# Two transformer blocks with windowed attention, product-key experts and gated FFN

A Trainium2 kernel in Tile, and a series of changes to it. Each change is traced through the code, then its result is given.

The kernel runs two blocks over 512 tokens held as four tiles of 128, with the residual stream in `hres`. Most projections split each F32 operand into a high and a low F32R part, `wload` and `split_psum` making the pairs on ScalarE and VectorE, and `mm3` adds three products in PSUM. The expert layer picks 16 experts per head with `top16`; token tile 0 gathers expert rows by the indices in `ix`, while tiles 1 to 3 use dense blocks weighted by a gate matrix stored in `wdr`. The generators `park_blocks` and `gather_steps` are advanced by `spread` to interleave that work with the selection. Semaphores come from the accesses in traced order, and a tile's slot is handed on when its last reader is done.

## The inputs

The reference program's inputs, by name, type and shape:

~~~text
x: float32 [1, 512, 1024]
ln_mix_g: float32 [1, 1024]
w_in: float32 [1, 1024, 3840]
b_in: float32 [1, 3840]
attn_sinks: float32 [1, 16]
w_attn_up: float32 [1, 1024, 1024]
w_pool_grp: float32 [1, 4, 128, 128]
pool_scale: float32 [1, 512]
w_pool_up: float32 [1, 512, 1024]
w_o: float32 [1, 1024, 1024]
ln_ffn_g: float32 [1, 1024]
w_query: float32 [1, 1024, 2048]
sub_keys: float32 [1, 8, 2, 128, 128]
u_experts: float32 [1, 16384, 1024]
v_experts: float32 [1, 16384, 1024]
ln_final_g: float32 [1024]
positions_2: int32 [1, 512]
pre_mix_norm_2: float32 [1, 1024]
w_in_2: float32 [1, 1024, 2560]
sgu_ln_gain_2: float32 [1, 512]
sgu_ln_bias_2: float32 [1, 512]
sgu_w_spatial_2: float32 [1, 8, 128, 128]
sgu_b_spatial_2: float32 [1, 8, 128]
attn_out_norm_2: float32 [1, 512]
sgu_out_norm_2: float32 [1, 512]
w_out_2: float32 [1, 1024, 1024]
post_mix_norm_2: float32 [1, 1024]
pre_ffn_norm_2: float32 [1, 1024]
w_gate_2: float32 [1, 1024, 2816]
w_up_2: float32 [1, 1024, 2816]
w_down_2: float32 [1, 2816, 1024]
post_ffn_norm_2: float32 [1, 1024]
~~~

## The kernel

This version passes the check below. Parts that the changes do not touch are left out, as marked.

~~~python
from contextlib import ExitStack
import numpy as np
import concourse.bass as bass
import concourse.tile as tile
from concourse import mybir
from concourse._compat import with_exitstack
F32 = mybir.dt.float32
F32R = mybir.dt.float32r
BF16 = mybir.dt.bfloat16
I32 = mybir.dt.int32
U32 = mybir.dt.uint32
AF = mybir.ActivationFunctionType
OP = mybir.AluOpType
AX = mybir.AxisListType
PSUM = bass.MemoryType.PSUM
S = 512
D = 1024
NT = S // 128
ND = D // 128
NEG = -1e30
NPARK = 68
NLEAD = 3
INV_FREQ = [1.0, 0.1939227432012558, 0.03760603070259094, 0.007292664609849453,
            0.0014142135623842478, 0.00027424818836152554, 5.3182957344688475e-05, 1.0313385246263351e-05]
TWO_PI = [6.28125, 0.0019378662109375, -2.562999725341797e-06, 3.968374517882012e-09]
PI_LO = 3.1415925
def row_bcast(ap, n):
    return bass.AP(tensor=ap.tensor, offset=ap.offset, ap=[[0, 128], [1, n]])
@with_exitstack
def body(ctx: ExitStack, tc: tile.TileContext, A: dict, out: bass.AP):
    nc = tc.nc
    V, SC, PE, GP, SY = nc.vector, nc.scalar, nc.tensor, nc.gpsimd, nc.sync
    const = ctx.enter_context(tc.tile_pool(name="const", bufs=1, reuse_waits="tile"))
    sm = ctx.enter_context(tc.tile_pool(name="sm", bufs=8, reuse_waits="tile"))
    ident = const.tile([128, 128], F32, name="ident")
    b_in = const.tile([128, 30], F32, name="b_in")
    pool_scale = const.tile([128, 4], F32, name="pool_scale")
    eps = const.tile([128, 2], F32, name="eps")
    V.memset(eps[:, 0:1], 1e-5)
    V.memset(eps[:, 1:2], 1e-6)
    def sqrt_ahead(after):
        w = sm.tile([128, 1], F32, name="warm", bufs=1)
        SC.activation(w, after, AF.Square)
        SC.activation(w, w, AF.Sqrt)
    sqrt_ahead(eps[:, 0:1])
    gn = ctx.enter_context(tc.tile_pool(name="gn", bufs=2, reuse_waits="tile"))
    def gain(name):
        g = gn.tile([128, D], F32, name="gain", tag="gain")
        SY.dma_start(g, row_bcast(A[name], D))
        return g
    def f(ap):
        return ap.bitcast(F32)
    def rstd_newton(var, which):
        w = sm.tile([128, 4], F32, name="nw")
        x, y, a, r = [w[:, k:k + 1] for k in range(4)]
        V.tensor_scalar(x, var, (1e-5, 1e-6)[which], None, op0=OP.add)
        V.tensor_scalar(a.bitcast(U32), x.bitcast(U32), 1, None, op0=OP.logical_shift_right)
        V.tensor_scalar(y.bitcast(U32), a.bitcast(U32), -1.0, 1597463007.0, op0=OP.mult, op1=OP.add)
        for c in (-3.0, -12.0, -768.0):
            V.scalar_tensor_tensor(a, x, y, y, op0=OP.mult, op1=OP.mult)
            V.scalar_tensor_tensor(y, a, c, y, op0=OP.add, op1=OP.mult)
        V.tensor_scalar(r, y, -1.0 / 8192.0, None, op0=OP.mult)
        return r
    def rstd_of(ss, n, which):
        sd = sm.tile([128, 1], F32, name="sd")
        SC.activation(sd, ss, AF.Sqrt, bias=eps[:, which:which + 1], scale=1.0 / n)
        r = sm.tile([128, 1], F32, name="rs")
        V.reciprocal(r, sd)
        return r
    def sumsq(junk_pool, x, n, scale=1.0):
        junk = junk_pool.tile([128, n], BF16, name="junk", tag="junk", bufs=1)
        ss = sm.tile([128, 1], F32, name="ss")
        SC.activation(junk, x, AF.Square, scale=scale, accum_out=ss)
        return ss
    def split_psum(ps, hi, lo, scale=None):
        if scale is None:
            SC.activation(hi, ps, AF.Copy)
            V.tensor_tensor(lo, ps, f(hi), op=OP.subtract)
        else:
            SC.activation(hi, ps, AF.Copy, scale=scale)
            V.scalar_tensor_tensor(lo, ps, scale, f(hi), op0=OP.mult, op1=OP.subtract)
    wps = []
    def wload(src, shape):
        pool = wps[-1]
        raw = pool.tile(shape, F32, name="wraw", tag="wraw", bufs=3)
        SY.dma_start(raw, src)
        hi = pool.tile(shape, F32R, name="whi", tag="whi")
        SC.activation(hi, raw, AF.Copy)
        lo = pool.tile(shape, F32R, name="wlo", tag="wlo")
        V.tensor_tensor(lo, raw, f(hi), op=OP.subtract)
        return hi, lo
    def mm3(ps, ah, al, bh, bl, start, stop):
        PE.matmul(ps, lhsT=ah, rhs=bh, start=start, stop=False)
        PE.matmul(ps, lhsT=ah, rhs=bl, start=False, stop=False)
        PE.matmul(ps, lhsT=al, rhs=bh, start=False, stop=stop)
    def to_feature(pst, xs_of, hi, lo, tiles=range(NT), nd=ND):
        for t in tiles:
            xs = xs_of(t)
            sl = slice(t * 128, (t + 1) * 128)
            for c in range(nd // 4):
                ps = pst.tile([128, 4, 128], F32, name="tr", tag="tr")
                for k in range(4):
                    d = 4 * c + k
                    PE.transpose(ps[:, k, :], xs[:, d * 128:(d + 1) * 128], ident)
                split_psum(ps, hi[:, 4 * c:4 * c + 4, sl], lo[:, 4 * c:4 * c + 4, sl])
    def fm_block(ps, wh, wl, xh, xl, nk):
        for k in range(nk):
            mm3(ps, wh[:, k, :], wl[:, k, :], xh[:, k, :], xl[:, k, :], k == 0, k == nk - 1)
    def halves(mm_pool, srcs, xh, xl, fill, parts=(0, 1)):
        ws = [wload(src, [128, ND, 128]) for src in srcs]
        pss = [mm_pool.tile([128, S], F32, name="mm", tag="mm") for _ in srcs]
        for part in parts:
            sl = slice(part * 256, part * 256 + 256)
            if part == parts[1]:
                fill()
            for (wh, wl), ps in zip(ws, pss):
                fm_block(ps[:, sl], wh, wl, xh[:, :, sl], xl[:, :, sl], ND)
        return pss
    def whole(x):
        return lambda k, sl: x[:, k, sl]
    def token_major(pools, wname, cols, nk, xh, xl, sink, lead=1, group=2, order=range(NT)):
        for n, c in enumerate(cols):
            pss = {t: p.tile([128, 512], F32, name="mm", tag="mm") for t, p in zip(order, pools)}
            kp0 = 0
            while kp0 < nk // 2:
                size = lead if n == 0 and kp0 == 0 else 1
                if kp0 + group >= nk // 2:
                    size = group
                kps = range(kp0, min(kp0 + size, nk // 2))
                ws = {kp: wload(A[wname][c, kp], [128, 2, 512]) for kp in kps}
                for t in order:
                    sl = slice(t * 128, (t + 1) * 128)
                    for kp in kps:
                        wh, wl = ws[kp]
                        for kk in range(2):
                            k = 2 * kp + kk
                            mm3(pss[t], xh(k, sl), xl(k, sl), wh[:, kk, :], wl[:, kk, :],
                                k == 0, k == nk - 1)
                    if kps[-1] == nk // 2 - 1:
                        sink(c, t, pss[t])
                kp0 = kps[-1] + 1
    with ExitStack() as st:
        wps.append(st.enter_context(tc.tile_pool(name="wpa", bufs=3, reuse_waits="tile")))
        ft = st.enter_context(tc.tile_pool(name="ft", bufs=2, reuse_waits="tile"))
        zq = st.enter_context(tc.tile_pool(name="zq", bufs=1, reuse_waits="tile"))
        sgp = st.enter_context(tc.tile_pool(name="sgp", bufs=1, reuse_waits="tile"))
        pmm = st.enter_context(tc.tile_pool(name="pmm", bufs=3, space=PSUM, reuse_waits="tile"))
        pst = st.enter_context(tc.tile_pool(name="pst", bufs=2, space=PSUM, reuse_waits="tile"))
        xh = ft.tile([128, ND, S], F32R, name="xh", tag="fh")
        xl = ft.tile([128, ND, S], F32R, name="xl", tag="fl")
        poh = zq.tile([128, 4, S], F32R, name="poh")
        pol = zq.tile([128, 4, S], F32R, name="pol")
        first = {}
        with ExitStack() as s1:
            wk = s1.enter_context(tc.tile_pool(name="wkn", bufs=2, reuse_waits="tile"))
            xts = []
            for t in range(NT):
                xt = wk.tile([128, D], F32, name="xt", bufs=4)
# ... lines 159 to 163 left out
            def xs_of(t):
                xt = xts[t]
                r = rstd_of(sumsq(wk, xt, D), D, 0)
                xs = wk.tile([128, D], F32, name="xs")
                V.scalar_tensor_tensor(xs, xt, r, g_mix, op0=OP.mult, op1=OP.mult)
                return xs
# ... lines 170 to 174 left out
        def zblock(blk):
            if blk in first:
                return first.pop(blk)
            wh, wl = wload(A["w_in"][blk], [128, ND, 128])
            ps = pmm.tile([128, S], F32, name="mm", tag="mm")
            fm_block(ps, wh, wl, xh, xl, ND)
            return ps
        with ExitStack() as s1:
            psc = s1.enter_context(tc.tile_pool(name="psc", bufs=1, space=PSUM, reuse_waits="tile"))
            zp = s1.enter_context(tc.tile_pool(name="zp", bufs=1, reuse_waits="tile"))
            mask = zp.tile([128, 256], F32, name="mask")
            SY.dma_start(mask, A["mask_swa"])
            sink = zp.tile([128, 16], F32, name="sink")
            SY.dma_start(sink, row_bcast(A["attn_sinks"], 16))
            recip = zp.tile([128, 4, 16], F32, name="recip")
            SY.dma_start(recip, A["pool_recip"])
            qT = zp.tile([128, 8, S], F32, name="qT")
            kT = zp.tile([128, S], F32, name="kT")
            vT = zp.tile([128, S], F32, name="vT")
            vtok = zp.tile([128, NT, 128], F32, name="vtok")
# ... lines 195 to 201 left out
            tps = pst.tile([128, 4, 128], F32, name="tr", tag="tr")
# ... lines 203 to 205 left out
            with ExitStack() as s2:
                wk = s2.enter_context(tc.tile_pool(name="wkp", bufs=2, reuse_waits="tile"))
                wgr = wk.tile([128, 4, 128], F32, name="wgr", bufs=1)
                SY.dma_start(wgr, A["w_pool_grp"])
                wgh = wk.tile([128, 4, 128], F32R, name="wgh", bufs=1)
                wgl = wk.tile([128, 4, 128], F32R, name="wgl", bufs=1)
                split_psum(wgr, wgh, wgl)
                for j in range(4):
                    ps = zblock(10 + j)
                    p = wk.tile([128, 16 + S], F32, name="pz")
# ... lines 216 to 218 left out
                    for lv in range(j + 1):
                        nx = wk.tile([128, 16 + S], F32, name="pw")
# ... lines 221 to 223 left out
                    ad = wk.tile([128, S], F32, name="pad", bufs=1)
# ... lines 225 to 227 left out
                    ah = wk.tile([128, S], F32R, name="pah", bufs=1)
                    al = wk.tile([128, S], F32R, name="pal", bufs=1)
                    split_psum(ad, ah, al)
                    ps = psc.tile([128, S], F32, name="sc", tag="sc", bufs=2)
                    mm3(ps, wgh[:, j, :], wgl[:, j, :], ah, al, True, True)
                    split_psum(ps, poh[:, j, :], pol[:, j, :], pool_scale[:, j:j + 1])
            att = s1.enter_context(tc.tile_pool(name="att", bufs=2, reuse_waits="tile"))
            oh = ft.tile([128, ND, S], F32R, name="oh", tag="fh")
            ol = ft.tile([128, ND, S], F32R, name="ol", tag="fl")
            for i in range(NT):
                nk = 1 if i == 0 else 2
                k0 = (i + 1 - nk) * 128
                o = att.tile([128, D], F32, name="otok", bufs=1)
                for g in range(2):
                    sl = slice(64 * g, 64 * g + 64)
                    mx = sm.tile([128, 8], F32, name="mx")
                    sb = att.tile([128, 8, 256], F32, name="sb")
                    for h in range(8):
                        if h % 2 == 0:
                            sp2 = psc.tile([128, 2, 256], F32, name="sc", tag="sc", bufs=2)
# ... lines 248 to 254 left out
                    m = sm.tile([128, 8], F32, name="m")
                    V.tensor_tensor(m, mx, sk, op=OP.max)
                    es = sm.tile([128, 8], F32, name="es")
                    V.tensor_tensor(es, sk, m, op=OP.subtract)
                    SC.activation(es, es, AF.Exp)
                    nm = sm.tile([128, 8], F32, name="nm")
                    V.tensor_scalar(nm, m, -1.0, None, op0=OP.mult)
                    sums = sm.tile([128, 8], F32, name="sums")
# ... lines 263 to 267 left out
                    po = psc.tile([128, 8, 64], F32, name="pv", tag="pv")
                    for hp in range(4):
                        tp = pst.tile([128, 4, 128], F32, name="tr", tag="tr")
                        pt = att.tile([128, 4, 128], F32, name="pt")
# ... lines 272 to 288 left out
                for c in range(2):
                    tp = pst.tile([128, 4, 128], F32, name="tr", tag="tr")
# ... lines 291 to 295 left out
            for c in range(8):
                for w in range(2):
                    blk = 14 + 8 * w + c
                    ps = zblock(blk)
                    s_ = sgp.tile([128, S], F32, name=f"sg{w}{c}")
                    SC.activation(s_, ps, AF.Sigmoid, bias=b_in[:, blk:blk + 1])
                    gates.append(s_)
        resid = ctx.enter_context(tc.tile_pool(name="resid", bufs=1, side="right", reuse_waits="tile"))
        hres = resid.tile([128, NT, D], F32, name="hres")
        for t in range(NT):
            SY.dma_start(hres[:, t, :], A["x"][t * 128:(t + 1) * 128, :])
        with ExitStack() as s1:
            pmx = s1.enter_context(tc.tile_pool(name="pmx", bufs=2, space=PSUM, reuse_waits="tile"))
            mh = ft.tile([128, ND, S], F32R, name="mh", tag="fh")
            ml = ft.tile([128, ND, S], F32R, name="ml", tag="fl")
            for c in range(8):
                sg = gates[2 * c:2 * c + 2]
                wh, wl = wload(A["w_attn_up"][c], [128, ND, 128])
                ps = pmm.tile([128, S], F32, name="mm", tag="mm")
# ... lines 315 to 317 left out
                ps = pmm.tile([128, S], F32, name="mm", tag="mm")
# ... lines 319 to 322 left out
            def to_h(c, t, ps):
                sl = slice(c * 512, (c + 1) * 512)
                V.tensor_tensor(hres[:, t, sl], hres[:, t, sl], ps, op=OP.add)
            sqrt_ahead(sg[0][:, 0:1])
            token_major([pmm] * 3 + [pmx], "w_o", range(2), ND, whole(mh), whole(ml), to_h)
    with ExitStack() as st:
        wp = st.enter_context(tc.tile_pool(name="wpb", bufs=4, reuse_waits="tile"))
        wps.append(wp)
        keep = st.enter_context(tc.tile_pool(name="keep", bufs=1, reuse_waits="tile"))
        dram = st.enter_context(tc.tile_pool(name="dram", bufs=1, space=bass.MemoryType.DRAM))
        hp = st.enter_context(tc.tile_pool(name="hp", bufs=4, reuse_waits="tile"))
        gt = st.enter_context(tc.tile_pool(name="gt", bufs=4, reuse_waits="tile"))
        psh = st.enter_context(tc.tile_pool(name="psh", bufs=2, space=PSUM, reuse_waits="tile"))
        TD = S - 128
        TG = 16
        NG = TD // TG
        wdr = dram.tile([NG, 128, 128, TG], F32, name="wdr")
        park = dram.tile([max(NPARK, 1), 128, TD], F32, name="park")
        gff = gain("g_ffn")
        io = keep.tile([128, 128], F32, name="io")
        SY.dma_start(io, row_bcast(A["iota"], 128))
        xtok = keep.tile([128, D], F32, name="xtok")
        ix = keep.tile([128, 128], I32, name="ix")
        gw0 = keep.tile([128, 128], F32, name="gw0")
        xh = keep.tile([128, ND, S], F32R, name="x2h")
        xl = keep.tile([128, ND, S], F32R, name="x2l")
        mix = ExitStack()
        pmm = mix.enter_context(tc.tile_pool(name="pmm2", bufs=2, space=PSUM, reuse_waits="tile"))
        with ExitStack() as s1:
            wk = s1.enter_context(tc.tile_pool(name="wk2", bufs=2, reuse_waits="tile"))
            pst = s1.enter_context(tc.tile_pool(name="pst2", bufs=2, space=PSUM, reuse_waits="tile"))
            def xs_of(t):
                xt = hres[:, t, :]
                r = rstd_of(sumsq(wk, xt, D), D, 0)
                xs = xtok if t == 0 else wk.tile([128, D], F32, name="xs")
                V.scalar_tensor_tensor(xs, xt, r, gff, op0=OP.mult, op1=OP.mult)
                return xs
# ... lines 360 to 362 left out
        def h_block(n):
            uh, ul = wload(A["u_cols"][n], [128, ND, 128])
            ps = psh.tile([128, TD], F32, name="hps", tag="hps")
            fm_block(ps, uh, ul, xh[:, :, 128:], xl[:, :, 128:], ND)
            hg = hp.tile([128, TD], F32, name="hg", tag="hg")
            SC.activation(hg, ps, AF.Gelu)
            return hg
        def park_blocks():
            for n in range(NPARK):
                SY.dma_start(park[n], h_block(NLEAD + n))
                yield
        def gather_steps():
            a = keep.tile([128, 128], F32, name="ga")
            for h in range(8):
                hs = slice(16 * h, 16 * h + 16)
                for s_ in range(16 * h, 16 * h + 16):
                    u = gt.tile([128, D], F32, name="gu", tag="gu")
                    GP.indirect_dma_start(out=u, out_offset=None, in_=A["u_experts"],
                                          in_offset=bass.IndirectOffsetOnAxis(ap=ix[:, s_:s_ + 1], axis=0))
                    V.tensor_tensor_reduce(out=u, in0=u, in1=xtok, scale=1.0, scalar=0.0,
                                           op0=OP.mult, op1=OP.add, accum_out=a[:, s_:s_ + 1])
                    yield
                SC.activation(a[:, hs], a[:, hs], AF.Gelu)
                V.tensor_tensor(a[:, hs], a[:, hs], gw0[:, hs], op=OP.mult)
                for s_ in range(16 * h, 16 * h + 16):
                    v = gt.tile([128, D], F32, name="gv", tag="gu")
                    GP.indirect_dma_start(out=v, out_offset=None, in_=A["v_experts"],
                                          in_offset=bass.IndirectOffsetOnAxis(ap=ix[:, s_:s_ + 1], axis=0))
                    V.scalar_tensor_tensor(hres[:, 0, :], v, a[:, s_:s_ + 1], hres[:, 0, :],
                                           op0=OP.mult, op1=OP.add)
                    yield
        parks = park_blocks()
        gathers = gather_steps()
        def spread(gen, n):
            for _ in range(n):
                next(gen, None)
        with mix as s1:
            rt = s1.enter_context(tc.tile_pool(name="rt", bufs=1, reuse_waits="tile"))
            psc = s1.enter_context(tc.tile_pool(name="psc2", bufs=2, space=PSUM, reuse_waits="tile"))
            psw = s1.enter_context(tc.tile_pool(name="psw", bufs=2, space=PSUM, reuse_waits="tile"))
            sv = rt.tile([128, NT, 16, 16], F32, name="sv")
            si = rt.tile([128, NT, 16, 16], U32, name="si")
            def top16(vals, idx, src, work):
                V.max(vals[:, 0:8], src)
                V.max_index(idx[:, 0:8], vals[:, 0:8], src)
                V.match_replace(work, vals[:, 0:8], src, -3.0e38)
                V.max(vals[:, 8:16], work)
                V.max_index(idx[:, 8:16], vals[:, 8:16], work)
            for hp_ in range(16):
                if hp_ < len(first):
                    ps = first[hp_]
                else:
                    wh, wl = wload(A["w_query"][hp_], [128, ND, 128])
                    ps = pmm.tile([128, S], F32, name="mm", tag="mm")
                    fm_block(ps, wh, wl, xh, xl, ND)
                q2 = rt.tile([128, S], F32, name="q2", bufs=2)
                SC.activation(q2, ps, AF.Copy)
                sk = rt.tile([128, 128], F32, name="sk", bufs=2)
                SY.dma_start(sk, A["sub_keys"][hp_])
                ps = psc.tile([128, NT, 128], F32, name="sc", tag="sc")
                for t in range(NT):
                    PE.matmul(ps[:, t, :], lhsT=q2[:, t * 128:(t + 1) * 128], rhs=sk)
                sc = rt.tile([128, NT, 128], F32, name="rsc", bufs=3)
                SC.activation(sc, ps, AF.Copy)
                if hp_ % 2:
                    spread(parks, 1)
                for t in range(NT):
                    tmp = rt.tile([128, 128], F32, name="rtmp", bufs=2)
                    top16(sv[:, t, hp_, :], si[:, t, hp_, :], sc[:, t, :], tmp)
            for t in range(NT):
                sif = rt.tile([128, 16, 16], BF16, name="sif", bufs=2)
                V.tensor_copy(sif, si[:, t])
                fv = rt.tile([128, 8, 16], F32, name="fv", bufs=2)
                fi = rt.tile([128, 8, 16], U32, name="fi", bufs=2)
                sp_ = sv[:, t].rearrange("p (h w) a -> p h w a", w=2)
                cand = rt.tile([128, 8, 112], F32, name="cand", bufs=2)
                V.tensor_tensor(cand[:, :, 0:64].rearrange("p h (a b) -> p h a b", b=16),
                                sp_[:, :, 0, 0:4, None].to_broadcast([128, 8, 4, 16]),
                                sp_[:, :, 1, None, :].to_broadcast([128, 8, 4, 16]), op=OP.add)
                V.tensor_tensor(cand[:, :, 64:112].rearrange("p h (a b) -> p h a b", b=4),
                                sp_[:, :, 0, 4:16, None].to_broadcast([128, 8, 12, 4]),
                                sp_[:, :, 1, None, 0:4].to_broadcast([128, 8, 12, 4]), op=OP.add)
                for h in range(8):
                    if h % 2:
                        spread(parks, 1)
                    ctmp = rt.tile([128, 112], F32, name="ctmp", bufs=2)
                    top16(fv[:, h, :], fi[:, h, :], cand[:, h, :], ctmp)
                fif = fi.rearrange("p h s -> p (h s)")
                over = rt.tile([128, 128], U32, name="over")
                V.tensor_scalar(over, fif, 64.0, -64.0, op0=OP.max, op1=OP.add)
                V.tensor_scalar(over, over, 2, None, op0=OP.logical_shift_right)
                V.scalar_tensor_tensor(fif, over, 12.0, fif, op0=OP.mult, op1=OP.add)
                sel = []
                for w in range(2):
                    spread(parks, 1)
                    ab = rt.tile([128, 128], U32, name=f"ab{w}")
                    if w == 0:
                        V.tensor_scalar(ab, fif, 4, None, op0=OP.logical_shift_right)
                    else:
                        V.tensor_scalar(ab, fif, 15, None, op0=OP.bitwise_and)
                    abf = rt.tile([128, 128], F32, name=f"abf{w}")
                    V.tensor_copy(abf, ab)
                    eq = rt.tile([128, 8, 16, 16], BF16, name="eq", bufs=2)
                    eqf = eq.rearrange("p h s a -> p (h s) a")
                    V.tensor_tensor(eqf, abf[:, :, None].to_broadcast([128, 128, 16]),
                                    io[:, None, 0:16].to_broadcast([128, 128, 16]), op=OP.is_equal)
                    src = sif.rearrange("p (h w) a -> p h w a", w=2)[:, :, w, None, :].to_broadcast([128, 8, 16, 16])
                    V.tensor_tensor(eq, eq, src, op=OP.mult)
                    for half in (8, 4, 2):
                        V.tensor_tensor(eqf[:, :, 0:half], eqf[:, :, 0:half], eqf[:, :, half:2 * half], op=OP.add)
                    sl_ = rt.tile([128, 128], F32, name=f"sel{w}")
                    V.tensor_tensor(sl_, eqf[:, :, 0], eqf[:, :, 1], op=OP.add)
                    sel.append(sl_)
                gw = gw0 if t == 0 else rt.tile([128, 128], F32, name="gw")
                g3 = gw.rearrange("p (h s) -> p h s", h=8)
                V.tensor_tensor(g3, fv, fv[:, :, 0:1].to_broadcast([128, 8, 16]), op=OP.subtract)
                SC.activation(gw, gw, AF.Exp)
                gs = sm.tile([128, 8], F32, name="gs")
                V.tensor_reduce(gs, g3, axis=AX.X, op=OP.add)
                V.reciprocal(gs, gs)
                V.tensor_tensor(g3, g3, gs[:, :, None].to_broadcast([128, 8, 16]), op=OP.mult)
                if t == 0:
                    ixf = rt.tile([128, 128], F32, name="ixf")
                    V.scalar_tensor_tensor(ixf, sel[0], 128.0, sel[1], op0=OP.mult, op1=OP.add)
                    V.tensor_copy(ix, ixf)
                    continue
                tp = psw.tile([128, 4, 128], F32, name="wps", tag="wps")
                for k, y in enumerate((sel[0], sel[1], gw)):
                    PE.transpose(tp[:, k, :], y, ident)
                sT = rt.tile([128, 3, 128], F32, name="sT", bufs=2)
                SC.activation(sT, tp[:, 0:3, :], AF.Copy)
                nT = rt.tile([128, 3, 128], F32, name="nT", bufs=2)
                SC.activation(nT, tp[:, 0:3, :], AF.Copy, scale=-1.0)
                for q in range(128 // TG):
                    stg = rt.tile([128, 128, TG], F32, name="stg", bufs=2)
                    for c in range(TG // 8):
                        t8 = q * TG + 8 * c
                        oj = rt.tile([128, 8, 128], F32, name="oj", bufs=2)
                        V.tensor_tensor(oj, io[:, None, :].to_broadcast([128, 8, 128]),
                                        sT[:, 1, t8:t8 + 8, None].to_broadcast([128, 8, 128]), op=OP.is_equal)
                        for e in range(2):
                            ps = psw.tile([128, 4, 128], F32, name="wps", tag="wps")
                            for k in range(4):
                                tok = t8 + 4 * e + k
                                og = rt.tile([128, 128], F32, name="og", bufs=4)
                                if k % 2 == 0:
                                    V.tensor_scalar(og, io, sT[:, 0, tok:tok + 1], sT[:, 2, tok:tok + 1],
                                                    op0=OP.is_equal, op1=OP.mult)
                                else:
                                    SC.activation(og, io, AF.Abs, bias=nT[:, 0, tok:tok + 1])
                                    SC.activation(og, og, AF.Relu, scale=nT[:, 2, tok:tok + 1],
                                                  bias=sT[:, 2, tok:tok + 1])
                                PE.matmul(ps[:, k, :], lhsT=oj[:, 4 * e + k, :], rhs=og)
                            o = 8 * c + 4 * e
                            SC.activation(stg[:, :, o:o + 4].rearrange("p i t -> p t i"), ps, AF.Copy)
                    SY.dma_start(wdr[(t - 1) * (128 // TG) + q], stg)
                    spread(parks, 2 - q % 2)
                    spread(gathers, 1 if t == 1 else 2)
        dn = st.enter_context(tc.tile_pool(name="dn", bufs=2, reuse_waits="tile"))
        wd = st.enter_context(tc.tile_pool(name="wd", bufs=3, reuse_waits="tile"))
        psa = st.enter_context(tc.tile_pool(name="psa", bufs=1, space=PSUM, reuse_waits="tile"))
        acc = [[psa.tile([128, 512], F32, name=f"acc{t}{c}") for c in range(2)] for t in range(3)]
        def parked(n):
            return NLEAD <= n < NLEAD + NPARK
        raws, spl, hgs, hws, wts = {}, {}, {}, {}, {}
        def dload(kind, n):
            if n >= 128:
                return
            if kind == "u":
                if parked(n):
                    hg = hp.tile([128, TD], F32, name="hg", tag="hg")
                    SY.dma_start(hg, park[n - NLEAD])
                    hgs[n] = hg
                    return
                pool, src = wp, A["u_cols"][n].rearrange("p k j -> p (k j)")
            else:
                pool, src = wd, A["v_experts"][n * 128:(n + 1) * 128, :]
            raw = pool.tile([128, D], F32, name="wraw", tag="wraw", bufs=3)
            SY.dma_start(raw, src)
            raws[kind, n] = raw
        def dsplit(kind, n):
            if n >= 128 or (kind == "u" and parked(n)):
                return
            pool = wp if kind == "u" else wd
            raw = raws.pop((kind, n))
            hi = pool.tile([128, D], F32R, name="whi", tag="whi")
            SC.activation(hi, raw, AF.Copy)
            lo = pool.tile([128, D], F32R, name="wlo", tag="wlo")
            V.tensor_tensor(lo, raw, f(hi), op=OP.subtract)
            spl[kind, n] = hi, lo
        def wtile(g):
            if g < 16:
                wt = dn.tile([128, NG, 8, TG], F32, name="wt")
                SY.dma_start(wt, wdr[:, :, 8 * g:8 * g + 8, :].rearrange("g j i t -> j g i t"))
                wts[g] = wt
        def h_stage(n):
            if n >= 128:
                return
            if not parked(n):
                uh, ul = [y.rearrange("p (k j) -> p k j", k=ND) for y in spl.pop(("u", n))]
                ps = psh.tile([128, TD], F32, name="hps", tag="hps")
                fm_block(ps, uh, ul, xh[:, :, 128:], xl[:, :, 128:], ND)
                hg = hp.tile([128, TD], F32, name="hg", tag="hg")
# ... lines 566 to 568 left out
            hw = dn.tile([128, TD], F32, name="hw")
            V.tensor_tensor(hw.rearrange("p (g t) -> p g t", g=NG), hg.rearrange("p (g t) -> p g t", g=NG),
                            wts[n // 8][:, :, n % 8, :], op=OP.mult)
            hh = dn.tile([128, TD], F32R, name="hh", bufs=4)
            hl = dn.tile([128, TD], F32R, name="hl", bufs=4)
# ... lines 574 to 576 left out
        def v_stage(n):
            hh, hl = hws.pop(n)
            vh, vl = spl.pop(("v", n))
            if n >= 125:
                tail[n] = hh, hl, vh, vl
            for t in range(3 if n < 125 else 0):
                sl = slice(t * 128, (t + 1) * 128)
                for c in range(2):
                    cs = slice(c * 512, (c + 1) * 512)
                    mm3(acc[t][c], hh[:, sl], hl[:, sl], vh[:, cs], vl[:, cs], n == 0, n == 127)
# ... lines 587 to 628 left out
    with ExitStack() as st:
        wps.append(st.enter_context(tc.tile_pool(name="wpc", bufs=4, reuse_waits="tile")))
        def xs_norm(wk, t, g):
            xt = hres[:, t, :]
            r = rstd_of(sumsq(wk, xt, D), D, 1)
            xs = wk.tile([128, D], F32, name="xs")
            V.scalar_tensor_tensor(xs, xt, r, g, op0=OP.mult, op1=OP.mult)
            return xs
        with ExitStack() as s2:
            ft = s2.enter_context(tc.tile_pool(name="ft3", bufs=1, side="right", reuse_waits="tile"))
            tk = s2.enter_context(tc.tile_pool(name="tk3", bufs=1, side="right", reuse_waits="tile"))
            wk = s2.enter_context(tc.tile_pool(name="wk3", bufs=2, side="right", reuse_waits="tile"))
            pmm = s2.enter_context(tc.tile_pool(name="pmm3", bufs=4, space=PSUM, reuse_waits="tile"))
            pst = s2.enter_context(tc.tile_pool(name="pst3", bufs=2, space=PSUM, reuse_waits="tile"))
            psc = s2.enter_context(tc.tile_pool(name="psc3", bufs=1, space=PSUM, reuse_waits="tile"))
            mask = tk.tile([128, 512], F32, name="mask_d")
            SY.dma_start(mask, A["mask_dil"])
            wsT = tk.tile([128, 8, 128], F32, name="wsT")
# ... lines 647 to 649 left out
            bsp = tk.tile([128, 8], F32, name="bsp")
            SY.dma_start(bsp, A["b_sp"])
            pos_i = tk.tile([128, NT], I32, name="pos_i")
            SY.dma_start(pos_i, A["positions"])
            pos = tk.tile([128, NT], F32, name="pos")
            V.tensor_copy(pos, pos_i)
            ang = tk.tile([128, NT, 8], F32, name="ang")
            for j in range(8):
                V.tensor_scalar(ang[:, :, j], pos, INV_FREQ[j], None, op0=OP.mult)
            kk = tk.tile([128, NT, 8], F32, name="kk")
# ... lines 660 to 665 left out
            sin = tk.tile([128, NT, 1, 8], F32, name="sin")
            cos = tk.tile([128, NT, 1, 8], F32, name="cos")
            SC.activation(sin[:, :, 0, :], ang, AF.Sin)
            an = tk.tile([128, NT, 8], F32, name="an")
# ... lines 670 to 673 left out
            xh = ft.tile([128, ND, S], F32R, name="x3h", tag="xh")
            xl = ft.tile([128, ND, S], F32R, name="x3l", tag="xl")
            with tc.tile_pool(name="wkx", bufs=2, reuse_waits="tile") as wkx:
                gfin = gain("ln_final_g")
                gpre = gain("g_pre2")
                def xs_final(t):
                    xt = hres[:, t, :]
                    r = rstd_of(sumsq(wkx, xt, D), D, 0)
                    V.scalar_tensor_tensor(xt, xt, r, gfin, op0=OP.mult, op1=OP.mult)
                    return xs_norm(wkx, t, gpre)
                to_feature(pst, xs_final, xh, xl)
            gln = gain("g_ln2")
            qk_T = [tk.tile([128, 4, S], F32, name=f"qkT{w}", tag=f"qkT{w}") for w in range(2)]
            va = tk.tile([128, NT, 512], F32, name="va")
            gu = tk.tile([128, NT, 512], F32, name="gu")
            gv = tk.tile([128, NT, 512], F32, name="gv")
            s3 = s2.enter_context(ExitStack())
            att = s3.enter_context(tc.tile_pool(name="att3", bufs=2, reuse_waits="tile"))
            def proj(c, t, ps):
                if c < 2:
                    q = wk.tile([128, 8, 64], F32, name="qtok", tag="qtok")
# ... lines 695 to 699 left out
                    r1 = wk.tile([128, 8, 8], F32, name="r1", bufs=1)
                    r2 = wk.tile([128, 8, 8], F32, name="r2", bufs=1)
                    r3 = wk.tile([128, 8, 8], F32, name="r3", bufs=1)
                    r4 = wk.tile([128, 8, 8], F32, name="r4", bufs=1)
# ... lines 704 to 709 left out
                    tp = pst.tile([128, 4, 128], F32, name="tr", tag="tr")
# ... lines 711 to 720 left out
                else:
                    y = gv[:, t, :]
                    SC.activation(y, ps, AF.Gelu)
                    st_ = sm.tile([128, 6], F32, name="bst")
                    V.bn_stats(st_, y)
                    ag = sm.tile([128, 2], F32, name="bag")
# ... lines 727 to 732 left out
            ch = [ft.tile([128, 4, S], F32R, name="ca")]
            cl = [ft.tile([128, 4, S], F32R, name="cb")]
            gcat = gain("g_cat2")
            def half_feature(y, t, k0):
                xs = wk.tile([128, 512], F32, name="xs2", tag="qtok")
                if k0 == 0:
                    r = rstd_newton(sumsq(wk, y, 512, 512 ** -0.5), 1)
                else:
                    r = rstd_of(sumsq(wk, y, 512), 512, 1)
                V.scalar_tensor_tensor(xs, y, r, gcat[:, k0 * 128:k0 * 128 + 512], op0=OP.mult, op1=OP.mult)
                ps = pst.tile([128, 4, 128], F32, name="tr", tag="tr")
                for k in range(4):
                    PE.transpose(ps[:, k, :], xs[:, k * 128:(k + 1) * 128], ident)
                sl = slice(t * 128, (t + 1) * 128)
                split_psum(ps, ch[k0 // 4][:, :, sl], cl[k0 // 4][:, :, sl])
            def scores(t):
                N = (t + 1) * 128
                sb = att.tile([128, 8, 512 if t % 2 else 384], F32, name="sb", tag=f"sb{t % 2}", bufs=1)
                mx = sm.tile([128, 8], F32, name="mx")
                for h in range(8):
                    sl = slice(64 * (h % 2), 64 * (h % 2) + 64)
                    sp = psc.tile([128, 512], F32, name="sc", tag="sc")
# ... lines 755 to 757 left out
                nm = sm.tile([128, 8], F32, name="nm")
                V.tensor_scalar(nm, mx, -1.0, None, op0=OP.mult)
                sums = sm.tile([128, 8], F32, name="sums")
# ... lines 761 to 765 left out
            def values(t, sb, sums):
                nk = t + 1
                o = att.tile([128, 512], F32, name="otok", bufs=1)
                po = psc.tile([128, 8, 64], F32, name="pv", tag="pv")
                for h in range(8):
                    tp = pst.tile([128, 4, 128], F32, name="tr", tag="tr")
                    for k in range(nk):
                        PE.transpose(tp[:, k, :], sb[:, h, k * 128:(k + 1) * 128], ident)
                    pt = att.tile([128, 4, 128], F32, name="pt")
# ... lines 775 to 784 left out
            def spatial():
                for g in range(8):
                    ps = psc.tile([128, NT, 64], F32, name="sc", tag="sc")
                    sl = slice(64 * g, 64 * g + 64)
                    PE.matmul(ps, lhsT=wsT[:, g, :], rhs=gv[:, :, sl])
                    SC.activation(gv[:, :, sl], ps, AF.Identity, bias=bsp[:, g:g + 1])
            got = {3: scores(3)}
            token_major([pmm] * 4, "w_in_2", (2,), ND, whole(xh), whole(xl), proj)
            got[2] = scores(2)
            values(3, *got[3])
            token_major([pmm] * 4, "w_in_2", (4,), ND, whole(xh), whole(xl), proj)
            got[1] = scores(1)
            values(2, *got[2])
# ... lines 798 to 801 left out
            ch.append(tk.tile([128, 4, S], F32R, name="cc", tag="qkT0"))
            cl.append(tk.tile([128, 4, S], F32R, name="cd", tag="qkT1"))
            token_major([pmm] * 4, "w_in_2", (3,), ND, whole(xh), whole(xl), proj)
            s3.close()
            gpm = gain("post_mix")
            gpf = gain("g_pf2")
            yt = ft.tile([128, NT, D], F32, name="yt", tag="xh")
            x4 = st.enter_context(tc.tile_pool(name="x4", bufs=1, reuse_waits="tile"))
            x4h = x4.tile([128, ND, S], F32R, name="x4h", tag="x4h")
            x4l = x4.tile([128, ND, S], F32R, name="x4l")
            def to_y(c, t, ps):
                SC.activation(yt[:, t, c * 512:(c + 1) * 512], ps, AF.Copy)
                if c == 1:
                    r = rstd_of(sumsq(wk, yt[:, t, :], D), D, 1)
                    V.scalar_tensor_tensor(yt[:, t, :], yt[:, t, :], r, gpm, op0=OP.mult, op1=OP.mult)
                    V.tensor_tensor(hres[:, t, :], hres[:, t, :], yt[:, t, :], op=OP.add)
                    r = rstd_of(sumsq(wk, hres[:, t, :], D), D, 1)
                    V.scalar_tensor_tensor(yt[:, t, :], hres[:, t, :], r, gpf, op0=OP.mult, op1=OP.mult)
                    if t > 1:
                        to_feature(pst, lambda t: yt[:, t, :], x4h, x4l, (t,))
            token_major([pmm] * 4, "w_out_2", range(2), ND, lambda k, sl: ch[k // 4][:, k % 4, sl], lambda k, sl: cl[k // 4][:, k % 4, sl], to_y, order=(3, 2, 1, 0))
            pss = halves(pmm, [A[w][c] for c in range(2) for w in ("w_gate", "w_up")], x4h, x4l,
                         lambda: to_feature(pst, lambda t: yt[:, t, :], x4h, x4l, (1, 0)), (1, 0))
            sg01 = gn.tile([128, 2, S], F32, name="sg01", tag="gain")
            for c in range(2):
                SC.activation(sg01[:, c, :], pss[2 * c], AF.Silu)
                V.tensor_tensor(sg01[:, c, :], sg01[:, c, :], pss[2 * c + 1], op=OP.mult)
        with ExitStack() as s2:
            wk = s2.enter_context(tc.tile_pool(name="wk4", bufs=2, reuse_waits="tile"))
            ft = s2.enter_context(tc.tile_pool(name="ft4", bufs=1, reuse_waits="tile"))
            pmm = s2.enter_context(tc.tile_pool(name="pmm4", bufs=8, space=PSUM, reuse_waits="tile"))
            def fblock(w, c):
                wh, wl = wload(A[w][c], [128, ND, 128])
                ps = pmm.tile([128, S], F32, name="mm", tag="mm")
                fm_block(ps, wh, wl, x4h, x4l, ND)
                return ps
            gpf = gain("post_ffn")
            fh = ft.tile([128, 22, S], F32R, name="fh")
            fl = ft.tile([128, 22, S], F32R, name="fl")
            for c in range(22):
                if c < 2:
                    sg = sg01[:, c, :]
                else:
                    ps = fblock("w_gate", c)
                    sg = wk.tile([128, S], F32, name="sg")
# ... lines 847 to 850 left out
            yf = x4.tile([128, NT, D], F32, name="yf", tag="x4h")
            def to_f(c, t, ps):
                SC.activation(yf[:, t, c * 512:(c + 1) * 512], ps, AF.Copy)
                if c == 1:
                    r = rstd_of(sumsq(wk, yf[:, t, :], D), D, 1)
                    V.scalar_tensor_tensor(yf[:, t, :], yf[:, t, :], r, gpf, op0=OP.mult, op1=OP.mult)
                    V.tensor_tensor(yf[:, t, :], yf[:, t, :], hres[:, t, :], op=OP.add)
                    SY.dma_start(out[t * 128:(t + 1) * 128, :], yf[:, t, :])
            token_major([pmm] * 4, "w_down", range(2), 22, whole(fh), whole(fl), to_f)
def _cols(w):
    k, n = w.shape
    return np.ascontiguousarray(w.reshape(k // 128, 128, n // 128, 128).transpose(2, 1, 0, 3))
def _rows(w):
    k, n = w.shape
    return np.ascontiguousarray(w.reshape(k // 256, 2, 128, n // 512, 512).transpose(3, 0, 2, 1, 4))
def _part(v):
    return np.ascontiguousarray(v.reshape(-1, 128).T)
def prepare(I):
    I = {k: np.asarray(v) for k, v in I.items()}
    A = {}
# ... lines 871 to 915 left out
def kernel(**inputs):
# ... lines 917 to 920 left out
    for name, a in prepare(inputs).items():
        arrays[f"in_{name}_dram"] = a
        aps[name] = nc.dram_tensor(f"in_{name}_dram", a.shape, mybir.dt.from_np(a.dtype), kind="ExternalInput").ap()
    out = nc.dram_tensor("out_0_dram", (S, D), F32, kind="ExternalOutput").ap()
# ... lines 925 to 929 left out
~~~

## The check

Each version is built for the chip and then run in the instruction-level simulator with its race detector on. The run must end, and the outputs must be finite and agree with the reference within bounds. A version can fail by a data race (a PSUM bank conflict among them), a semaphore race, a deadlock, NaN or inf, wrong values, a read of memory that it has not written, or a refusal by the build. The simulator fills memory that was never written with NaN and refuses most reads of bytes that still belong to an earlier tile. Tile gives a tile its slot at its first write; tiles of one tag take their slots in the order in which the code first writes them, while other ready work may be reordered; a deadlock over slots is found when the kernel is built.

## Change 1, to the kernel above

~~~diff
--- before.py
+++ after.py
@@ -20,6 +20,9 @@
 NEG = -1e30
 NPARK = 68
 NLEAD = 3
+GATH = (0, 1, 2, 2)
+PARKS = ((), (2, 2), (2, 2), (2, 2))
+OGV = ((), (0, 2), (0, 2), (0, 2))
 INV_FREQ = [1.0, 0.1939227432012558, 0.03760603070259094, 0.007292664609849453,
             0.0014142135623842478, 0.00027424818836152554, 5.3182957344688475e-05, 1.0313385246263351e-05]
 TWO_PI = [6.28125, 0.0019378662109375, -2.562999725341797e-06, 3.968374517882012e-09]
@@ -402,6 +405,8 @@
             psw = s1.enter_context(tc.tile_pool(name="psw", bufs=2, space=PSUM, reuse_waits="tile"))
             sv = rt.tile([128, NT, 16, 16], F32, name="sv")
             si = rt.tile([128, NT, 16, 16], U32, name="si")
+            fv = rt.tile([128, NT, 8, 16], F32, name="fv")
+            fi = rt.tile([128, NT, 8, 16], U32, name="fi")
             def top16(vals, idx, src, work):
                 V.max(vals[:, 0:8], src)
                 V.max_index(idx[:, 0:8], vals[:, 0:8], src)
@@ -429,25 +434,23 @@
                 for t in range(NT):
                     tmp = rt.tile([128, 128], F32, name="rtmp", bufs=2)
                     top16(sv[:, t, hp_, :], si[:, t, hp_, :], sc[:, t, :], tmp)
-            for t in range(NT):
+                if hp_ % 2 == 0:
+                    continue
+                h = hp_ // 2
+                cand = rt.tile([128, NT, 112], F32, name="cand", bufs=2)
+                V.tensor_tensor(cand[:, :, 0:64].rearrange("p t (a b) -> p t a b", b=16),
+                                sv[:, :, hp_ - 1, 0:4, None].to_broadcast([128, NT, 4, 16]),
+                                sv[:, :, hp_, None, :].to_broadcast([128, NT, 4, 16]), op=OP.add)
+                V.tensor_tensor(cand[:, :, 64:112].rearrange("p t (a b) -> p t a b", b=4),
+                                sv[:, :, hp_ - 1, 4:16, None].to_broadcast([128, NT, 12, 4]),
+                                sv[:, :, hp_, None, 0:4].to_broadcast([128, NT, 12, 4]), op=OP.add)
+                for t in range(NT):
+                    ctmp = rt.tile([128, 112], F32, name="ctmp", bufs=2)
+                    top16(fv[:, t, h, :], fi[:, t, h, :], cand[:, t, :], ctmp)
+            def decode(t):
                 sif = rt.tile([128, 16, 16], BF16, name="sif", bufs=2)
                 V.tensor_copy(sif, si[:, t])
-                fv = rt.tile([128, 8, 16], F32, name="fv", bufs=2)
-                fi = rt.tile([128, 8, 16], U32, name="fi", bufs=2)
-                sp_ = sv[:, t].rearrange("p (h w) a -> p h w a", w=2)
-                cand = rt.tile([128, 8, 112], F32, name="cand", bufs=2)
-                V.tensor_tensor(cand[:, :, 0:64].rearrange("p h (a b) -> p h a b", b=16),
-                                sp_[:, :, 0, 0:4, None].to_broadcast([128, 8, 4, 16]),
-                                sp_[:, :, 1, None, :].to_broadcast([128, 8, 4, 16]), op=OP.add)
-                V.tensor_tensor(cand[:, :, 64:112].rearrange("p h (a b) -> p h a b", b=4),
-                                sp_[:, :, 0, 4:16, None].to_broadcast([128, 8, 12, 4]),
-                                sp_[:, :, 1, None, 0:4].to_broadcast([128, 8, 12, 4]), op=OP.add)
-                for h in range(8):
-                    if h % 2:
-                        spread(parks, 1)
-                    ctmp = rt.tile([128, 112], F32, name="ctmp", bufs=2)
-                    top16(fv[:, h, :], fi[:, h, :], cand[:, h, :], ctmp)
-                fif = fi.rearrange("p h s -> p (h s)")
+                fif = fi[:, t].rearrange("p h s -> p (h s)")
                 over = rt.tile([128, 128], U32, name="over")
                 V.tensor_scalar(over, fif, 64.0, -64.0, op0=OP.max, op1=OP.add)
                 V.tensor_scalar(over, over, 2, None, op0=OP.logical_shift_right)
@@ -475,7 +478,7 @@
                     sel.append(sl_)
                 gw = gw0 if t == 0 else rt.tile([128, 128], F32, name="gw")
                 g3 = gw.rearrange("p (h s) -> p h s", h=8)
-                V.tensor_tensor(g3, fv, fv[:, :, 0:1].to_broadcast([128, 8, 16]), op=OP.subtract)
+                V.tensor_tensor(g3, fv[:, t], fv[:, t, :, 0:1].to_broadcast([128, 8, 16]), op=OP.subtract)
                 SC.activation(gw, gw, AF.Exp)
                 gs = sm.tile([128, 8], F32, name="gs")
                 V.tensor_reduce(gs, g3, axis=AX.X, op=OP.add)
@@ -485,7 +488,7 @@
                     ixf = rt.tile([128, 128], F32, name="ixf")
                     V.scalar_tensor_tensor(ixf, sel[0], 128.0, sel[1], op0=OP.mult, op1=OP.add)
                     V.tensor_copy(ix, ixf)
-                    continue
+                    return None
                 tp = psw.tile([128, 4, 128], F32, name="wps", tag="wps")
                 for k, y in enumerate((sel[0], sel[1], gw)):
                     PE.transpose(tp[:, k, :], y, ident)
@@ -493,6 +496,8 @@
                 SC.activation(sT, tp[:, 0:3, :], AF.Copy)
                 nT = rt.tile([128, 3, 128], F32, name="nT", bufs=2)
                 SC.activation(nT, tp[:, 0:3, :], AF.Copy, scale=-1.0)
+                return sT, nT
+            def gate_matrix(t, sT, nT):
                 for q in range(128 // TG):
                     stg = rt.tile([128, 128, TG], F32, name="stg", bufs=2)
                     for c in range(TG // 8):
@@ -505,7 +510,7 @@
                             for k in range(4):
                                 tok = t8 + 4 * e + k
                                 og = rt.tile([128, 128], F32, name="og", bufs=4)
-                                if k % 2 == 0:
+                                if k in OGV[t]:
                                     V.tensor_scalar(og, io, sT[:, 0, tok:tok + 1], sT[:, 2, tok:tok + 1],
                                                     op0=OP.is_equal, op1=OP.mult)
                                 else:
@@ -516,8 +521,15 @@
                             o = 8 * c + 4 * e
                             SC.activation(stg[:, :, o:o + 4].rearrange("p i t -> p t i"), ps, AF.Copy)
                     SY.dma_start(wdr[(t - 1) * (128 // TG) + q], stg)
-                    spread(parks, 2 - q % 2)
-                    spread(gathers, 1 if t == 1 else 2)
+                    spread(parks, PARKS[t][q % 2])
+                    spread(gathers, GATH[t])
+            decode(0)
+            ahead = {1: decode(1)}
+            for t in range(1, NT):
+                if t + 1 < NT:
+                    ahead[t + 1] = decode(t + 1)
+                gate_matrix(t, *ahead.pop(t))
+            spread(parks, NPARK)
         dn = st.enter_context(tc.tile_pool(name="dn", bufs=2, reuse_waits="tile"))
         wd = st.enter_context(tc.tile_pool(name="wd", bufs=3, reuse_waits="tile"))
         psa = st.enter_context(tc.tile_pool(name="psa", bufs=1, space=PSUM, reuse_waits="tile"))
~~~

The change moves the candidate `top16` into the `hp_` loop with all-token `fv` and `fi`, splits the per-token loop into `decode` and `gate_matrix` with `decode` one token ahead, and re-paces `parks`. Two things are to be checked: whether `sT` and `nT` of token tile t keep their slots until `gate_matrix(t)` has read them, and whether every `park` block is written before `dload` reads it.

`sT` and `nT` have `bufs=2`, and only `decode(1)`, `decode(2)` and `decode(3)` write them, because `decode(0)` meets `return None` first. `decode(1)` fills one slot of each, and in trip t = 1 `decode(2)` fills the other while `gate_matrix(1)` reads the first. `decode(3)` needs that first slot in trip t = 2, when all eight `q` of `gate_matrix(1)` already stand earlier in the trace. It waits for readers that need nothing from it, so two slots suffice. `fv[:, t]` and `fi[:, t]` are complete for every t, since the `hp_` loop ends before the first `decode`.

`park_blocks` yields once per block, 68 times. The `hp_` loop takes 8 steps on odd `hp_`, the four `decode` calls take 2 each, and `gate_matrix` takes 2 for each of 8 `q` in 3 trips: 8 + 8 + 48 = 64. `spread(parks, NPARK)` then takes the last 4 and receives `None` afterwards. `dload` is defined below that line, so its reads of `park[0]` to `park[67]` are traced behind the stores.

Verdict: it passes the check.

Result: the version passed the check.

## Change 2, on top of change 1

~~~diff
--- before.py
+++ after.py
@@ -22,6 +22,8 @@
 NLEAD = 3
 GATH = (0, 1, 2, 2)
 PARKS = ((), (2, 2), (2, 2), (2, 2))
+PARKQ = (1, 1)
+DECODE = {(1, 1): 0, (1, 4): 2, (2, 3): 3}
 OGV = ((), (0, 2), (0, 2), (0, 2))
 INV_FREQ = [1.0, 0.1939227432012558, 0.03760603070259094, 0.007292664609849453,
             0.0014142135623842478, 0.00027424818836152554, 5.3182957344688475e-05, 1.0313385246263351e-05]
@@ -429,8 +431,7 @@
                     PE.matmul(ps[:, t, :], lhsT=q2[:, t * 128:(t + 1) * 128], rhs=sk)
                 sc = rt.tile([128, NT, 128], F32, name="rsc", bufs=3)
                 SC.activation(sc, ps, AF.Copy)
-                if hp_ % 2:
-                    spread(parks, 1)
+                spread(parks, PARKQ[hp_ % 2])
                 for t in range(NT):
                     tmp = rt.tile([128, 128], F32, name="rtmp", bufs=2)
                     top16(sv[:, t, hp_, :], si[:, t, hp_, :], sc[:, t, :], tmp)
@@ -497,8 +498,8 @@
                 nT = rt.tile([128, 3, 128], F32, name="nT", bufs=2)
                 SC.activation(nT, tp[:, 0:3, :], AF.Copy, scale=-1.0)
                 return sT, nT
-            def gate_matrix(t, sT, nT):
-                for q in range(128 // TG):
+            def gate_matrix(t, q, sT, nT):
+                if 1:
                     stg = rt.tile([128, 128, TG], F32, name="stg", bufs=2)
                     for c in range(TG // 8):
                         t8 = q * TG + 8 * c
@@ -522,13 +523,15 @@
                             SC.activation(stg[:, :, o:o + 4].rearrange("p i t -> p t i"), ps, AF.Copy)
                     SY.dma_start(wdr[(t - 1) * (128 // TG) + q], stg)
                     spread(parks, PARKS[t][q % 2])
-                    spread(gathers, GATH[t])
-            decode(0)
+                    if 0 in ahead:
+                        spread(gathers, GATH[t])
             ahead = {1: decode(1)}
             for t in range(1, NT):
-                if t + 1 < NT:
-                    ahead[t + 1] = decode(t + 1)
-                gate_matrix(t, *ahead.pop(t))
+                for q in range(128 // TG):
+                    if (t, q) in DECODE:
+                        n = DECODE[t, q]
+                        ahead[n] = decode(n)
+                    gate_matrix(t, q, *ahead[t])
             spread(parks, NPARK)
         dn = st.enter_context(tc.tile_pool(name="dn", bufs=2, reuse_waits="tile"))
         wd = st.enter_context(tc.tile_pool(name="wd", bufs=3, reuse_waits="tile"))
@@ -831,7 +834,7 @@
                     V.scalar_tensor_tensor(yt[:, t, :], hres[:, t, :], r, gpf, op0=OP.mult, op1=OP.mult)
                     if t > 1:
                         to_feature(pst, lambda t: yt[:, t, :], x4h, x4l, (t,))
-            token_major([pmm] * 4, "w_out_2", range(2), ND, lambda k, sl: ch[k // 4][:, k % 4, sl], lambda k, sl: cl[k // 4][:, k % 4, sl], to_y, order=(3, 2, 1, 0))
+            token_major([pmm] * 4, "w_out_2", range(2), ND, lambda k, sl: ch[k // 4][:, k % 4, sl], lambda k, sl: cl[k // 4][:, k % 4, sl], to_y, group=3, order=(3, 2, 1, 0))
             pss = halves(pmm, [A[w][c] for c in range(2) for w in ("w_gate", "w_up")], x4h, x4l,
                          lambda: to_feature(pst, lambda t: yt[:, t, :], x4h, x4l, (1, 0)), (1, 0))
             sg01 = gn.tile([128, 2, S], F32, name="sg01", tag="gain")
~~~

The change runs `gate_matrix` one `q` at a time, places `decode` calls by `DECODE`, holds `gathers` until `0 in ahead`, re-paces `parks`, and sets `group=3` for `w_out_2`. Two things are to be checked: whether each `decode` precedes every reader of its `sT`, `nT`, `ix` and `gw0`, and whether the `whi`, `wlo` and `wraw` slots of `wpc` suffice for three weight pairs per group.

The calls run `decode(1)`, then `decode(0)` at (1, 1), `decode(2)` at (1, 4) and `decode(3)` at (2, 3). `gate_matrix(2, 0, ...)` and `gate_matrix(3, 0, ...)` come later than the `decode` that feeds them. `sT` and `nT` have two slots each: tiles 1 and 2 hold them, and tile 3 takes the slot of tile 1, whose eight `gate_matrix` steps ended before t = 2. At (1, 0) the key 0 is not in `ahead`, so no gather step is traced. From (1, 1) on, `decode(0)` has already written `ix` and `gw0`, so every gather read follows those writes.

With `nk // 2` = 4, `group=3` and `lead=1`, each column of `w_out_2` loads `kp` 0 alone and then `kp` 1, 2, 3. At most three `whi` and three `wlo` must be held across the token loop, and `wpc` has four of each. A `wraw` slot is free once its copy and its subtraction are done, whatever the matmuls do. The next column, and the four pairs of `halves`, reuse slots whose matmuls stand earlier in the trace.

Verdict: it passes the check.

Result: the version passed the check.

## Change 3, on top of change 1

~~~diff
--- before.py
+++ after.py
@@ -510,7 +510,7 @@
                             for k in range(4):
                                 tok = t8 + 4 * e + k
                                 og = rt.tile([128, 128], F32, name="og", bufs=4)
-                                if k in OGV[t]:
+                                if k % 2 == 0:
                                     V.tensor_scalar(og, io, sT[:, 0, tok:tok + 1], sT[:, 2, tok:tok + 1],
                                                     op0=OP.is_equal, op1=OP.mult)
                                 else:
@@ -831,7 +831,7 @@
                     V.scalar_tensor_tensor(yt[:, t, :], hres[:, t, :], r, gpf, op0=OP.mult, op1=OP.mult)
                     if t > 1:
                         to_feature(pst, lambda t: yt[:, t, :], x4h, x4l, (t,))
-            token_major([pmm] * 4, "w_out_2", range(2), ND, lambda k, sl: ch[k // 4][:, k % 4, sl], lambda k, sl: cl[k // 4][:, k % 4, sl], to_y, order=(3, 2, 1, 0))
+            token_major([pmm] * 4, "w_out_2", range(2), ND, lambda k, sl: ch[k // 4][:, k % 4, sl], lambda k, sl: cl[k // 4][:, k % 4, sl], to_y, group=3, order=(3, 2, 1, 0))
             pss = halves(pmm, [A[w][c] for c in range(2) for w in ("w_gate", "w_up")], x4h, x4l,
                          lambda: to_feature(pst, lambda t: yt[:, t, :], x4h, x4l, (1, 0)), (1, 0))
             sg01 = gn.tile([128, 2, S], F32, name="sg01", tag="gain")
~~~

The change selects the engine for `og` by `k % 2 == 0` instead of `OGV[t]` and passes `group=3` to `token_major` for `w_out_2`. Two things are to be checked: whether the `wpc` slots hold all weight pairs of a group until its last token tile has read them, and whether each `og` holds the same one-hot gate row on either engine before its matmul.

`wpc` gives `whi` and `wlo` four slots each. For `w_out_2`, `nk // 2` is 4. At `kp0` = 0 the test `0 + 3 >= 4` is false, so one pair is loaded; at `kp0` = 1 it is true, so `kps` is 1, 2, 3. These three pairs must live until t = 0, the last of `order=(3, 2, 1, 0)`, has read them, and three fit in four. `wraw` has three slots, each freed by the copy and the subtraction inside `wload`. The next column starts over slots whose matmuls come earlier, and none of those matmuls needs a later load.

`OGV[t]` is `(0, 2)` for t = 1, 2, 3, and k runs 0 to 3, so `k % 2 == 0` picks the same k. VectorE writes the gate g where `io` equals the index and 0 elsewhere. The Trainium skill's ScalarE page gives `func(scale * in + bias)`: `AF.Abs` yields the distance d, and `AF.Relu` yields max(0, g - g·d). That is g at d = 0 and 0 for integer d of 1 or more, since the softmax weight g is not negative. Each matmul reads its `og` after these writes.

Verdict: it passes the check.

Result: the version passed the check.

## Change 4, to the kernel above

~~~diff
--- before.py
+++ after.py
@@ -493,6 +493,8 @@
                 SC.activation(sT, tp[:, 0:3, :], AF.Copy)
                 nT = rt.tile([128, 3, 128], F32, name="nT", bufs=2)
                 SC.activation(nT, tp[:, 0:3, :], AF.Copy, scale=-1.0)
+                return sT, nT
+            def gate_matrix(t, sT, nT):
                 for q in range(128 // TG):
                     stg = rt.tile([128, 128, TG], F32, name="stg", bufs=2)
                     for c in range(TG // 8):
~~~

The change inserts `return sT, nT` and the header `def gate_matrix(t, sT, nT):` between the writes of `sT` and `nT` and the loop over `q`. Two things are to be checked: whether the loop over `q` runs for each t from 1 to 3 so that all of `wdr` is written, and whether the tracing of `body` continues to the stores into `out`.

The lines before the insertion stand in `for t in range(NT):`, directly in `body`, not in a nested function. At t = 0 the branch `if t == 0:` ends in `continue`. At t = 1 the code writes `sT` and `nT` and meets `return sT, nT`, which leaves `body` itself. The `def gate_matrix(t, sT, nT):` line after the loop is never reached, so the loop over `q` runs for no t and `SY.dma_start(wdr[(t - 1) * (128 // TG) + q], stg)` is traced zero times out of 24. The reader of `wdr`, in `wtile`, is not reached either, so nothing fails there.

The return also unwinds the `with` blocks and closes their pools, and the context builds whatever was traced up to then. The rest of the expert layer, the second block and the `w_down` call of `token_major` lie below it. The store `SY.dma_start(out[t * 128:(t + 1) * 128, :], yf[:, t, :])` is in `to_f`, which only that call uses. None of the four stores of 128 rows is issued, so all 512 × 1024 elements of `out` remain memory that was never written, which the simulator fills with NaN.

Verdict: it produces NaN or inf.

Result: the version produced NaN or inf.

~~~text
output 0 (1, 512, 1024): relative error nan (under 2e-2 is asked for); farthest at (0, 0, 0): nan for -0.038476407527923584; 524288 of 524288 elements are not finite
~~~

## Change 5, on top of change 2

~~~diff
--- before.py
+++ after.py
@@ -523,8 +523,7 @@
                             SC.activation(stg[:, :, o:o + 4].rearrange("p i t -> p t i"), ps, AF.Copy)
                     SY.dma_start(wdr[(t - 1) * (128 // TG) + q], stg)
                     spread(parks, PARKS[t][q % 2])
-                    if 0 in ahead:
-                        spread(gathers, GATH[t])
+                    spread(gathers, GATH[t])
             ahead = {1: decode(1)}
             for t in range(1, NT):
                 for q in range(128 // TG):
~~~

The change removes the condition `if 0 in ahead` so that `spread(gathers, GATH[t])` runs after every `gate_matrix` step. Two things are to be checked: whether the gather steps taken here and later add up to the full sequence of `gather_steps`, and whether `ix` and `gw0` are written by `decode(0)` before any gather step reads them.

`gather_steps` yields 8 × 32 = 256 times and keeps its place between calls. The loop now takes 8 steps at t = 1 and 16 at each of t = 2 and 3, so 40 where the version it starts from took 39. A generator neither skips nor repeats a step, so the sequence keeps its order and its steps merely come one place earlier, the first at (1, 0).

That step is traced at the end of `gate_matrix(1, 0, ...)`. It issues `GP.indirect_dma_start` with `ap=ix[:, s_:s_ + 1]` for `s_` = 0. `DECODE` places `decode(0)`, whose `V.tensor_copy(ix, ixf)` writes `ix`, at (1, 1), after this read. `gw0` is not touched before the 17th step, at (2, 4), so only `ix` is early.

With no earlier write of `ix` in the trace, the read gets no wait on one; the write in `decode(0)` is instead ordered behind the read. The hand-over of the slot's bytes from their former owners belongs to the first write too. `keep` takes space that closed first-stage pools, such as `ft` with `mh`, gave back, so nothing done for `ix` orders the GpSimd read behind their last writes: a data race, with stale bytes as row indices.

Verdict: it fails with a data race.

Result: the version failed with a data race.

~~~text
RaceCondition: Single-core race (core 0)
READ(ix_2811) without proper synchronization with prior op WRITE(mh_2079) which is Activation instruction #199, but this READ is only synchronized with Activation instructions through #195.
Prior Instruction I-2464 : ACT Activation wait:S[DVE_49]>=271 out=[dt.float32r@mh_2079_set+3072:[[4096, 128], [1, 512]]] in=[dt.float32@sg06_1964_set:[[512, 128], [1, 512]], 0, 1, 0] func=ActivationFunctionType.Copy  update:S[Activation_49]++1
[cut]
~~~
